# A change to a kernel

A Trainium2 kernel in Tile. Each change is traced through the code before it is run; then its result is given, and at the end why.

## The inputs

From the reference program:

~~~python
D_MODEL = 2048
BATCH = 1
SEQ = 1024
DEPTH = 1
D_MIX = D_MODEL
POOL_WIDTH = D_MIX // 2
SSM_WIDTH = D_MIX - POOL_WIDTH
POOL_WINDOWS = (2, 4, 8, 16)
N_POOL_GROUPS = len(POOL_WINDOWS)
POOL_GROUP = POOL_WIDTH // N_POOL_GROUPS
SSM_GROUP = 16
N_SSM_GROUPS = SSM_WIDTH // SSM_GROUP
SSM_STATE = 64
PLE_DIM = 256
EPS = 1e-6
DT_MIN = 1e-3
DT_MAX = 1e-1
A_RE_MAX = -1e-4
kernel_name = "hybrid_pool_s5_parallel_heads"
_drawn_inputs = setup_inputs
def setup_inputs(seed: int = 0) -> dict:
    key = jax.random.key(seed)
    ks = jax.random.split(key, 20)
    f32 = jnp.float32
    n = lambda k, shape, s: jax.random.normal(k, shape, f32) * s
    x = jax.random.normal(ks[0], (BATCH, SEQ, D_MODEL), f32)
    p = jax.random.normal(ks[1], (DEPTH, BATCH, SEQ, PLE_DIM), f32)
    norm_gain = 1.0 + n(ks[2], (DEPTH, D_MODEL), 0.02)
    w_in = n(ks[3], (DEPTH, D_MODEL, 2 * D_MIX), D_MODEL ** -0.5)
    w_pool = n(ks[4], (DEPTH, N_POOL_GROUPS, POOL_GROUP, POOL_GROUP), POOL_GROUP ** -0.5)
    pool_scale = 1.0 + n(ks[5], (DEPTH, POOL_WIDTH), 0.02)
    a_re = -0.5 + n(ks[6], (DEPTH, N_SSM_GROUPS, SSM_STATE), 0.01)
    a_im = (math.pi * jnp.arange(SSM_STATE, dtype=f32))[None, None, :] + n(
        ks[7], (DEPTH, N_SSM_GROUPS, SSM_STATE), 0.01)
    log_dt = jax.random.uniform(ks[8], (DEPTH, N_SSM_GROUPS), f32,
                                math.log(DT_MIN), math.log(DT_MAX))
    b_scale = (2.0 * SSM_GROUP) ** -0.5
    b_re = n(ks[9], (DEPTH, N_SSM_GROUPS, SSM_STATE, SSM_GROUP), b_scale)
    b_im = n(ks[10], (DEPTH, N_SSM_GROUPS, SSM_STATE, SSM_GROUP), b_scale)
    c_scale = SSM_STATE ** -0.5
    c_re = n(ks[11], (DEPTH, N_SSM_GROUPS, SSM_GROUP, SSM_STATE), c_scale)
    c_im = n(ks[12], (DEPTH, N_SSM_GROUPS, SSM_GROUP, SSM_STATE), c_scale)
    d_skip = n(ks[13], (DEPTH, SSM_WIDTH), 1.0)
    w_glu = n(ks[14], (DEPTH, SSM_WIDTH, 2 * SSM_WIDTH), SSM_WIDTH ** -0.5)
    w_out = n(ks[15], (DEPTH, D_MIX, D_MODEL), D_MIX ** -0.5)
    w_ple = n(ks[16], (DEPTH, PLE_DIM, D_MODEL), PLE_DIM ** -0.5)
    w_ple_gate = n(ks[17], (DEPTH, D_MODEL, D_MODEL), D_MODEL ** -0.5)
    final_gain = 1.0 + n(ks[18], (D_MODEL,), 0.02)
    return {"x": x, "p": p, "norm_gain": norm_gain, "w_in": w_in, "w_pool": w_pool,
            "pool_scale": pool_scale, "a_re": a_re, "a_im": a_im, "log_dt": log_dt,
            "b_re": b_re, "b_im": b_im, "c_re": c_re, "c_im": c_im, "d_skip": d_skip,
            "w_glu": w_glu, "w_out": w_out, "w_ple": w_ple, "w_ple_gate": w_ple_gate,
            "final_gain": final_gain}
def setup_inputs(seed=0):
    import zlib
    import numpy as np
    out = dict(_drawn_inputs(seed))
    spreads = {}
    factors = {'norm_gain': 5.666,
     'pool_scale': 22.026,
     'a_re': 64.0,
     'a_im': 41.92,
     'log_dt': 42.184,
     'b_re': 58.896,
     'b_im': 58.88,
     'c_re': 59.28,
     'c_im': 58.264,
     'final_gain': 8.054,
     'p': 7.946,
     'w_ple': 7.938,
     'w_ple_gate': 8.0}
    for name, (base, spread) in spreads.items():
        noise = np.random.default_rng([zlib.crc32(name.encode()), seed]).standard_normal(out[name].shape)
        drawn = base * np.exp(spread * noise) if base else spread * noise
        out[name] = __import__('jax').numpy.asarray(drawn.astype(out[name].dtype))
    for name, factor in factors.items():
        out[name] = (out[name] * factor).astype(out[name].dtype)
    return out
~~~

## The kernel

This version passes the check below. Parts that the changes do not touch are left out, as marked.

~~~python
from contextlib import ExitStack
import concourse.bass as bass
import concourse.tile as tile
from concourse import mybir
from concourse._compat import with_exitstack
from concourse.masks import make_identity
F32 = mybir.dt.float32
F32R = mybir.dt.float32r
I32 = mybir.dt.int32
AF = mybir.ActivationFunctionType
ALU = mybir.AluOpType
PSUM = bass.MemoryType.PSUM
DRAM = bass.MemoryType.DRAM
P = 128
L = 1024
HT = 512
D = 2048
KD = D // P
W = 1024
KW = W // P
G = 64
N = 64
C = 16
T = 8
NC = L // T
EPS = 1e-6
A_RE_MAX = -1e-4
MAGIC = 12582912.0
NW = 6
@with_exitstack
def hybrid_trunk(ctx: ExitStack, tc: tile.TileContext, x, p, norm_gain, w_in, w_pool, pool_scale,
                 a_re, a_im, log_dt, b_re, b_im, c_re, c_im, d_skip, w_glu, w_out, w_ple,
                 w_ple_gate, final_gain, out):
    nc = tc.nc
    sp = nc.sync
    dve = nc.vector
    act = nc.scalar
    pool = nc.gpsimd
    pe = nc.tensor
    x = x[0]
    p = p[0, 0]
    out = out[0]
    w_in = w_in[0].rearrange("(k p) c -> p k c", p=P)
    w_pool = w_pool[0]
# ... lines 45 to 48 left out
    cst = ctx.enter_context(tc.tile_pool(name="cst", bufs=1))
    s_p = ctx.enter_context(tc.tile_pool(name="s_p", bufs=32))
    q_p = ctx.enter_context(tc.tile_pool(name="q_p", bufs=2))
    r_p = ctx.enter_context(tc.tile_pool(name="r_p", bufs=3))
    w_p = ctx.enter_context(tc.tile_pool(name="w_p", bufs=NW))
    st_p = ctx.enter_context(tc.tile_pool(name="st_p", bufs=11))
    mm_p = ctx.enter_context(tc.tile_pool(name="mm_p", bufs=4, space=PSUM))
    aux_p = ctx.enter_context(tc.tile_pool(name="aux_p", bufs=4, space=PSUM))
    dr = ctx.enter_context(tc.tile_pool(name="dr", bufs=1, space=DRAM))
    ctx.enter_context(tc.manual_schedule())
    xT_d = dr.tile([D, L], F32, name="xT_d")
    u_d = dr.tile([W, T, NC], F32, name="u_d")
    g_d = dr.tile([W, T, NC], F32, name="g_d")
    sg_d = dr.tile([W, L], F32, name="sg_d")
    pg_d = dr.tile([W, L], F32, name="pg_d")
    ya_d = dr.tile([W, L], F32, name="ya_d")
    h_d = dr.tile([D, L], F32, name="h_d")
    B_d = dr.tile([P, G, P], F32, name="B_d")
    L_d = dr.tile([P, G, P], F32, name="L_d")
    K_d = dr.tile([G * C * P + P], F32, name="K_d")
    def st(dt=F32, shape=(P, HT), name="st"):
        return st_p.tile(list(shape), dt, tag="st", name=name)
    def slot(name):
        return s_p.tile([P, 2, HT], F32R, tag="S", name=name)
    def aux(name="aux"):
        return aux_p.tile([P, HT], F32, tag="aux", name=name)
    def f(ap):
        return ap.bitcast(F32)
    def tt(eng, o, a, b, op):
        eng.tensor_tensor(out=o, in0=a, in1=b, op=op)
    def ts(eng, o, a, s1, op0, s2=None, op1=None):
        if op1 is None:
            eng.tensor_scalar(out=o, in0=a, scalar1=s1, scalar2=None, op0=op0)
        else:
            eng.tensor_scalar(out=o, in0=a, scalar1=s1, scalar2=s2, op0=op0, op1=op1)
    def stt(o, a, s, b, op0, op1):
        dve.scalar_tensor_tensor(out=o, in0=a, scalar=s, in1=b, op0=op0, op1=op1)
    par = st(name="par")[0:40, 0:P]
    sp.dma_start(out=par[0:16], in_=norm_gain[0].rearrange("(k p) -> k p", p=P))
    sp.dma_start(out=par[16:32], in_=final_gain.rearrange("(k p) -> k p", p=P))
    sp.dma_start(out=par[32:40], in_=pool_scale[0].rearrange("(k p) -> k p", p=P))
    ident = cst.tile([P, P], F32, name="ident")
    make_identity(nc, ident)
    ones = cst.tile([P, P], F32, name="ones")
    dve.memset(ones, 1.0)
    inv = cst.tile([P, 16], F32, name="inv")
    for i in range(16):
        pool.memset(inv[:, i:i + 1], 1.0 / (i + 1))
    sgn = cst.tile([P, 2], F32, name="sgn")
    pool.memset(sgn[0:64, 0:1], -1.0)
    pool.memset(sgn[64:128, 0:1], 1.0)
    pool.memset(sgn[0:64, 1:2], 1.0)
    pool.memset(sgn[64:128, 1:2], -1.0)
    mhalf = cst.tile([P, 4], F32, name="mhalf")
    pool.memset(mhalf, -0.5)
    AR = cst.tile([P, 64], F32, name="AR")
    AI = cst.tile([P, 64], F32, name="AI")
    AR2 = cst.tile([P, 64], F32, name="AR2")
    AI2 = cst.tile([P, 64], F32, name="AI2")
    tA = cst.tile([P, 64], F32, name="tA")
    tB = cst.tile([P, 64], F32, name="tB")
    dT = cst.tile([16, G], F32, name="dT")
    parT = cst.tile([P, 40], F32, name="parT")
    mask = cst.tile([P, T], F32, name="mask")
    mk = st(name="mk")[0:T, 0:P]
    pool.memset(mk, 0.0)
    for i in range(T):
        pool.memset(mk.rearrange("p (c i) -> p c i", i=T)[0:T - i, :, i], 1.0)
    rstd = cst.tile([P, L], F32, tag="rs", name="rstd")
    ssq = cst.tile([P, 2, 4, 8], F32, name="ssq")
    rs4 = cst.tile([P, 2, 4], F32, name="rs4")
    chunks = []
    steps = []
    def chunk(ap, nk):
        chunks.append({"ap": ap, "nk": nk, "raw": None, "last": None})
        return len(chunks) - 1
    def step(ch, kk, mats, pre=(), post=()):
        chunks[ch]["last"] = len(steps)
        steps.append({"ch": ch, "kk": kk, "mats": mats, "pre": list(pre), "post": list(post),
                      "w": None, "nw": 1, "dur": 1.28 * len(mats)})
    def wide_step(ch, mats, post=()):
        if ch is not None:
            chunks[ch]["last"] = len(steps)
        steps.append({"ch": ch, "kk": None, "mats": mats, "pre": [], "post": list(post),
                      "w": None, "nw": 0 if ch is None else 2, "dur": 0.64 * len(mats)})
    acts = {}
    banks = {}
    bg = []
    clock = [0.0, 0.0]
    late = []
    def store(o, i, n=1):
        late.append([n, o, i])
    def emit_stores(every=False):
        for e in list(late):
            e[0] -= 1
            if e[0] < 0 or every:
                late.remove(e)
                sp.dma_start(out=e[1], in_=e[2])
    def load(c):
        ch = chunks[c]
        ch["raw"] = r_p.tile([P, 4, P], F32, tag="raw", name="raw")
        o = ch["raw"][:, 0:ch["nk"]]
        if len(ch["ap"].shape) == 2:
            o = o.rearrange("p a c -> p (a c)")
        sp.dma_start(out=o, in_=ch["ap"])
    def split(s):
        sd = steps[s]
        if sd["ch"] is None:
            return
        if sd["kk"] is None:
            raw = chunks[sd["ch"]]["raw"].rearrange("p a c -> p (a c)")
            sd["w"] = split_wide(raw)
            return
        raw = chunks[sd["ch"]]["raw"][:, sd["kk"]:sd["kk"] + 2]
        w = w_p.tile([P, 2, 2, P], F32R, tag="w", name="w")
        act.copy(out=w[:, 0], in_=raw)
        tt(dve, w[:, 1], raw, f(w[:, 0]), ALU.subtract)
        sd["w"] = w
    def split_wide(raw):
        hi, lo = (w_p.tile([P, 2, 2, P], F32R, tag="w", name="w").rearrange(
            "p a b c -> p (a b c)") for _ in range(2))
        act.copy(out=hi, in_=raw)
        tt(dve, lo, raw, f(hi), ALU.subtract)
        return hi, lo
    def run_mats(s):
        sd = steps[s]
        w = sd["w"]
        if sd["kk"] is None:
            for key, new, ak, cols, wk, start, stop in sd["mats"]:
                if start:
                    banks[key] = new()
                hi, lo = w or acts[wk]
                a = acts[ak]
                for j, (ai, b) in enumerate(((0, hi), (0, lo), (1, hi))):
                    pe.matmul(out=banks[key], lhsT=a[:, ai, cols], rhs=b, start=start and j == 0,
                              stop=stop and j == 2)
            return
        for key, ks, start, stop in sd["mats"]:
            if start:
                banks[key] = mm_p.tile([P, HT], F32, tag="mm", name="mm")
        for i in range(2):
            for j, (wi, ai) in enumerate(((0, 0), (0, 1), (1, 0))):
                for key, ks, start, stop in sd["mats"]:
                    a = acts[ks[i]]
                    pe.matmul(out=banks[key], lhsT=w[:, wi, i], rhs=a[:, ai],
                              start=start and i == 0 and j == 0, stop=stop and i == 1 and j == 2)
    SA = 4
    state = {"split": 0, "load": 0}
    def emit_loads():
        while state["load"] < len(chunks):
            c = state["load"]
            if c >= 3 and chunks[c - 3]["last"] >= state["split"]:
                return
            load(c)
            state["load"] += 1
    def emit(s):
        emit_loads()
        emit_stores()
        while (state["split"] <= min(s + SA, len(steps) - 1)
               and sum(d["nw"] for d in steps[s:state["split"] + 1]) <= NW):
            split(state["split"])
            state["split"] += 1
        sd = steps[s]
        for fn in sd["pre"]:
            fn()
        while clock[1] <= clock[0]:
            for g in list(bg):
                if next(g, "end") == "end":
                    bg.remove(g)
            clock[1] += 2.56
        run_mats(s)
        clock[0] += sd["dur"]
        for fn in sd["post"]:
            fn()
        sd["w"] = None
    def block(wap, ks, halves, akey, bkey, post):
        n = len(ks)
        for c0 in range(0, n, 4):
            nk = min(4, n - c0)
            ch = chunk(wap[:, c0:c0 + nk], nk)
            for kk in range(0, nk, 2):
                k = c0 + kk
                mats = [((bkey, h), [(akey(ks[k + i]), h) for i in range(2)], k == 0, k + 2 == n)
                        for h in halves]
                last = k + 2 == n
                step(ch, kk, mats, post=[(lambda h=h: post(h)) for h in halves] if last else ())
    xq = {}
    def x_load(h, j):
        if h and j < 6:
            xq[h, j] = s_p.tile([P, 4, 256], F32, tag="S", name="xs")
        else:
            if j % 4 == 0 or (h and j == 6):
                xq["t"] = q_p.tile([P, 4, 4, 256], F32, tag="Q", name="xq")
            xq[h, j] = xq["t"][:, j % 4]
        sp.dma_start(out=xq[h, j],
                     in_=x[h * HT:(h + 1) * HT, j * 256:(j + 1) * 256].rearrange(
                         "(t q) c -> q t c", q=P))
    def x_proc(h, j):
        xr = xq.pop((h, j))
        for d in range(2):
            k = 2 * j + d
            b = aux()
            for i in range(4):
                pe.transpose(b[:, i * P:(i + 1) * P], xr[:, i, d * P:(d + 1) * P], ident)
            xt = st(name="xt")
            act.copy(out=xt, in_=b)
            sl = slot("hn")
            acts[("hn", k), h] = sl
            ts(dve, sl[:, 0], xt, parT[:, k:k + 1], ALU.mult)
            stt(sl[:, 1], xt, parT[:, k:k + 1], f(sl[:, 0]), ALU.mult, ALU.subtract)
            store(xT_d[k * P:(k + 1) * P, h * HT:(h + 1) * HT], xt, 2)
        junk = st(name="junk")
        for i in range(4):
            act.activation(out=junk[:, 0:256], in_=xr[:, i], func=AF.Square,
                           accum_out=ssq[:, h, i, j:j + 1])
    def x_rstd_a(h):
        dve.tensor_reduce(out=rs4[:, h], in_=ssq[:, h], axis=mybir.AxisListType.X, op=ALU.add)
        ts(dve, rs4[:, h], rs4[:, h], 1.0 / D, ALU.mult, EPS, ALU.add)
        tt(pool, rs4[:, h], rs4[:, h], mhalf, ALU.pow)
    def x_rstd_d(h):
        dg = st(name="dg")
        for i in range(4):
            ts(dve, dg[:, i * P:(i + 1) * P], ident, rs4[:, h, i:i + 1], ALU.mult)
        xq["dg", h] = dg
    def x_rstd_b(h):
        b = aux()
        dg = xq.pop(("dg", h))
        for i in range(4):
            pe.matmul(out=b[:, i * P:(i + 1) * P], lhsT=ones, rhs=dg[:, i * P:(i + 1) * P],
                      start=True, stop=True)
        act.copy(out=rstd[:, h * HT:(h + 1) * HT], in_=b)
    def rs(h):
        return rstd[:, h * HT:(h + 1) * HT]
    def u_post(mb):
        def post(h):
            o = st(name="u")
            b = banks.pop((("u", mb), h))
            tt(dve, o.rearrange("p (t k) -> p k t", t=T), b.rearrange("p (k t) -> p k t", t=T),
               rs(h).rearrange("p (k t) -> p k t", t=T), ALU.mult)
            store(u_d[mb * P:(mb + 1) * P, :, h * 64:(h + 1) * 64],
                  o.rearrange("p (t k) -> p t k", t=T))
        return post
    def gate_post(nm, mb, dst):
        def post(h):
            a = st(name="ga")
            b = banks.pop(((nm, mb), h))
            tt(dve, a, b, rs(h), ALU.mult)
            s = st(name="gs")
            act.activation(out=s, in_=a, func=AF.Sigmoid)
            tt(pool if nm == "sg" else dve, s, s, a, ALU.mult)
            store(dst[mb * P:(mb + 1) * P, h * HT:(h + 1) * HT], s, 2)
        return post
    def hn_key(k):
        return ("hn", k)
    ALLK = list(range(KD))
    def in_cols(col):
        return w_in[:, :, col * P:(col + 1) * P]
    NH = 3
    for h in range(2):
        for c0 in range(0, KD, 4):
            chs = [chunk(in_cols(16 + mb)[:, c0:c0 + 4], 4) for mb in range(NH)]
            order = [(kk, mb) for kk in (0, 2) for mb in range(NH)]
            if c0 in (4, 8):
                order.sort(key=lambda a: a[1])
            for kk, mb in order:
                k = c0 + kk
                step(chs[mb], kk, [((("u", mb), h), [(("hn", k), h), (("hn", k + 1), h)],
                                    k == 0, k + 2 == KD)],
                     post=[lambda mb=mb, h=h: u_post(mb)(h)] if k + 2 == KD else ())
    for j in range(8):
        at = max(0, 3 * j - 4)
        steps[at]["pre"].append(lambda j=j: x_proc(0, j))
    for j in range(8):
        at = 3 * j + 3
        steps[at]["pre"].insert(0, lambda j=j: x_load(1, j))
        steps[at + 13]["pre"].append(lambda j=j: x_proc(1, j))
    steps[18]["pre"].append(lambda: x_rstd_a(0))
    steps[20]["pre"].append(lambda: x_rstd_d(0))
    steps[21]["pre"].append(lambda: x_rstd_b(0))
    steps[39]["pre"].append(lambda: x_rstd_a(1))
    steps[41]["pre"].append(lambda: x_rstd_d(1))
    steps[42]["pre"].append(lambda: x_rstd_b(1))
    for mb in range(NH, KW):
        block(in_cols(16 + mb), ALLK, (0, 1), hn_key, ("u", mb), u_post(mb))
    pr = {}
    def wait(n):
        for _ in range(n):
            yield
    def both(*gens):
        gens = list(gens)
        while gens:
            gens = [g for g in gens if next(g, "end") != "end"]
            yield
    def ss_prep():
        qa = q_p.tile([P, 4096], F32, tag="Q", name="qa")
        qb = q_p.tile([P, 4096], F32, tag="Q", name="qb")
        PR = qa[:, 0:576].rearrange("p (i g) -> p i g", i=9)
        PI = qa[:, 576:1152].rearrange("p (i g) -> p i g", i=9)
# ... lines 347 to 355 left out
        for j in range(2):
            sp.dma_start(out=nav[:, 0, j], in_=a_re[0])
            sp.dma_start(out=nav[:, 1, j], in_=a_im[0])
        sp.dma_start(out=na[0:64, 256:272], in_=d_skip[0].rearrange("(g c) -> g c", c=C))
        sp.dma_start(out=tmp[:, 0], in_=log_dt[0].partition_broadcast(P))
        nb = qb[0:64, 0:2048].rearrange("g (q c) -> g q c", c=C)
        for r, src in enumerate((b_re, b_im)):
            sp.dma_start(out=qb[0:64, r * 1024:(r + 1) * 1024],
                         in_=src[0].rearrange("g n c -> g (n c)"))
        yield
# ... lines 366 to 368 left out
        for r in range(2):
            pe.transpose(b[:, r * 64:(r + 1) * 64], na[0:64, r * 128:(r + 1) * 128],
                         ident[0:64, 0:64])
        pe.transpose(b[0:16, 128:192], na[0:64, 256:272], ident[0:64, 0:64])
        LR, LI, DT, MG, AN, K_, R_, E_, S_, CO, QR, QI, X1, X2 = (tmp[:, i] for i in range(1, 15))
        dve.tensor_copy(out=dT, in_=b[0:16, 128:192])
        ts(dve, LR, b[:, 0:64], A_RE_MAX, ALU.min)
        dve.tensor_copy(out=LI, in_=b[:, 64:128])
        for j in range(2):
            b = aux()
            for c in range(8):
                pe.transpose(b[:, c * 64:(c + 1) * 64], nb[:, :, 8 * j + c], ident[0:64, 0:64])
            bv = b.rearrange("p (c g) -> p g c", c=8)
            sl = slice(8 * j, 8 * j + 8)
            act.copy(out=pr["L1"][:, :, sl], in_=bv)
            dve.tensor_copy(out=pr["L2"][0:64, :, sl], in_=bv[64:128])
            dve.tensor_copy(out=pr["L2"][64:128, :, sl], in_=bv[0:64])
            yield
        def exp(o, a):
            ts(pool, R_, a, -87.0, ALU.max, 88.0, ALU.min)
            ts(pool, K_, R_, 1.4426950408889634, ALU.mult, MAGIC, ALU.add)
            ts(pool, K_, K_, MAGIC, ALU.subtract)
            for v in (-0.693359375, 2.12194440e-4):
                ts(pool, E_, K_, v, ALU.mult)
                tt(pool, R_, R_, E_, ALU.add)
            c = [1.0, 1.0, 1 / 2, 1 / 6, 1 / 24, 1 / 120, 1 / 720, 1 / 5040]
            ts(pool, E_, R_, c[7], ALU.mult)
            for i in range(6, 0, -1):
                ts(pool, E_, E_, c[i], ALU.add)
                tt(pool, E_, E_, R_, ALU.mult)
            ts(pool, K_, K_, 127.0, ALU.add, 8388608.0, ALU.mult)
            pool.tensor_copy(out=S_.bitcast(I32), in_=K_)
            ts(pool, E_, E_, 1.0, ALU.add)
            tt(pool, o, E_, S_, ALU.mult)
        tt(pool, X1, LR, LR, ALU.mult)
        tt(pool, X2, LI, LI, ALU.mult)
        tt(pool, X1, X1, X2, ALU.add)
        exp(DT, tmp[:, 0])
        yield from wait(4)
        dve.reciprocal(out=X1, in_=X1)
        tt(pool, X2, LR, DT, ALU.mult)
        exp(MG, X2)
        yield from wait(4)
        tt(pool, AN, LI, DT, ALU.mult)
        ts(pool, K_, AN, 0.15915494309189535, ALU.mult, MAGIC, ALU.add)
        ts(pool, K_, K_, MAGIC, ALU.subtract)
        for v in (-6.28125, -0.0019350051879882812, -3.019915981956753e-07):
# ... lines 416 to 461 left out
        def bc(v):
            return v.unsqueeze(2).to_broadcast([P, G, C])
# ... lines 464 to 472 left out
    def bc4(v, g0):
        return v[:, g0:g0 + 4].unsqueeze(2).to_broadcast([P, 4, T, C])
    def pw(v, g0, i0):
        return v[:, i0:i0 + T, g0:g0 + 4].rearrange("p i g -> p g i").unsqueeze(3).to_broadcast(
            [P, 4, T, C])
# ... lines 478 to 503 left out
        sp.dma_start(out=K_d[G * C * P:].unsqueeze(0), in_=z[0:1, 0:P])
# ... lines 505 to 563 left out
    V = {}
    def u_rows(dst, g0):
        sp.dma_start(out=dst.rearrange("p (g k) -> p g k", g=4),
                     in_=u_d.rearrange("(g c) t k -> (c t) g k", c=C)[:, g0:g0 + 4])
    def ss_v():
        for i in range(2):
            V[i] = q_p.tile([P, 64, 64], F32, tag="Q", name="V")
        tiles = {}
        def ld(g0):
            if g0 < G:
                bt = st(name="vb")
                ut = st(name="vu")
                sp.dma_start(out=bt.rearrange("p (g m) -> p g m", g=4), in_=B_d[:, g0:g0 + 4])
                u_rows(ut, g0)
                tiles[g0] = bt, ut
        ld(0)
        yield
        ld(4)
        yield
        for g0 in range(0, G, 4):
            ld(g0 + 8)
            bt, ut = tiles.pop(g0)
            b = aux()
            for i in range(4):
                pe.matmul(out=b[:, i * P:(i + 1) * P], lhsT=bt[:, i * P:(i + 1) * P],
                          rhs=ut[:, i * P:(i + 1) * P], start=True, stop=True)
            n = 0
            bv = b.rearrange("p (c e k) -> p c e k", c=2, e=2)
            for e in range(2):
                for r in range(2):
                    for hf in range(2):
                        o = V[hf][e * 64:e * 64 + 64, :, r * 32 + g0 // 2:r * 32 + g0 // 2 + 2]
                        i = bv[r * 64:r * 64 + 64, :, e, hf * 64:hf * 64 + 64]
                        if n % 2:
                            dve.tensor_copy(out=o.rearrange("p k c -> p c k"), in_=i)
                        else:
                            act.copy(out=o.rearrange("p k c -> p c k"), in_=i)
                        n += 1
            yield
    def cmul(eng, cur, prev, ar, ai, t1, t2):
        tt(eng, t1, prev, ar, ALU.mult)
        n = len(prev.shape)
        a, b = ("p (r c) -> p r c", 1) if n == 2 else ("p k (r c) -> p k r c", 2)
        sw = prev.rearrange(a, r=2)
        sw = sw[:, ::-1] if n == 2 else sw[:, :, ::-1]
        tt(eng, t2.rearrange(a, r=2), sw, ai.rearrange(a, r=2), ALU.mult)
        tt(eng, cur, cur, t1, ALU.add)
        tt(eng, cur, cur, t2, ALU.add)
    def bulk(eng, cur, prev):
        n = cur.shape[1]
        t1 = st(name="t1")[:, 0:n * 64].rearrange("p (k c) -> p k c", c=64)
        t2 = st(name="t2")[:, 0:n * 64].rearrange("p (k c) -> p k c", c=64)
        cmul(eng, cur, prev, AR.unsqueeze(1).to_broadcast([P, n, 64]),
             AI.unsqueeze(1).to_broadcast([P, n, 64]), t1, t2)
    def ss_scan():
        for j in range(8):
            v = V[j // 4][:, (j % 4) * 16:(j % 4) * 16 + 16]
            bulk(pool if j % 2 else dve, v[:, 1::2], v[:, 0::2])
            yield
        yield
        for k in range(3, NC, 2):
            prev = V[(k - 2) // 64][:, (k - 2) % 64]
            cur = V[k // 64][:, k % 64]
            cmul(dve, cur, prev, AR2, AI2, tA, tB)
            if k % 16 == 15:
                a = k - 15
                v = V[a // 64]
                a %= 64
                if a:
                    bulk(pool, v[:, a:a + 16:2], v[:, a - 1:a + 14:2])
                else:
                    bulk(pool, v[:, 2:16:2], v[:, 1:14:2])
                    if k > 64:
                        bulk(pool, v[:, 0:1], V[0][:, 63:64])
            if k % 4 == 3:
                yield
        yield
    def ss_y():
        tiles = {}
        def ld(g0):
            if g0 >= G:
                return
            lt, ttl, ut, sv = (st(name=nm) for nm in ("yl", "yt", "yu", "ys"))
            sp.dma_start(out=lt.rearrange("p (g m) -> p g m", g=4), in_=L_d[:, g0:g0 + 4])
            kr = K_d[g0 * C * P:]
            sp.dma_start(out=ttl.rearrange("p (g m) -> p g m", g=4),
                         in_=bass.AP(tensor=kr.tensor, offset=kr.offset,
                                     ap=[[C, P], [C * P, 4], [1, P]]))
            u_rows(ut, g0)
            tiles[g0] = lt, ttl, ut, sv
        def mask_t(g0):
            lt, tr, ut, sv = tiles[g0]
            tm = st(name="ytm")
            tt(pool, tm.rearrange("p (g c i) -> p g i c", g=4, i=T),
               tr.rearrange("p (g i c) -> p g i c", g=4, i=T),
               mask.unsqueeze(1).unsqueeze(3).to_broadcast([P, 4, T, C]), ALU.mult)
            tiles[g0] = lt, tm, ut, sv
        def shift(g0):
# ... lines 662 to 666 left out
            for e in range(2):
                dve.memset(sv[:, e, :, 0:1], 0.0)
                for r in range(2):
                    for hf in range(2):
# ... lines 671 to 674 left out
                        if n % 2:
                            dve.tensor_copy(out=o, in_=i)
                        else:
                            act.copy(out=o, in_=i)
                        n += 1
        ld(0)
        shift(0)
        yield
        mask_t(0)
        yield
        for g0 in range(0, G, 4):
            lt, ttl, ut, sv = tiles.pop(g0)
            b = aux()
            for i in range(4):
                o = b[:, i * P:(i + 1) * P]
                pe.matmul(out=o, lhsT=ttl[:, i * P:(i + 1) * P], rhs=ut[:, i * P:(i + 1) * P],
                          start=True, stop=False)
                pe.matmul(out=o, lhsT=lt[:, i * P:(i + 1) * P], rhs=sv[:, i * P:(i + 1) * P],
                          start=False, stop=True)
            del lt, ttl, ut, sv
            ld(g0 + 4)
            shift(g0 + 4)
            q = st(name="yq")
            act.activation(out=q, in_=b, func=AF.Square)
            c0 = 1.5957691216057308
            ts(dve, q, q, c0 * 0.044715, ALU.mult, c0, ALU.add)
            tt(dve, q, q, b, ALU.mult)
            act.activation(out=q, in_=q, func=AF.Sigmoid)
            tt(dve, q, q, b, ALU.mult)
            store(g_d.rearrange("(g c) t k -> (c t) g k", c=C)[:, g0:g0 + 4],
                  q.rearrange("p (g k) -> p g k", g=4))
            yield
            if g0 + 4 < G:
                mask_t(g0 + 4)
            yield
    def ssm():
        yield from ss_prep()
        yield from both(ss_b(), ss_l())
        yield
        yield from ss_v()
        yield from ss_scan()
        yield from ss_y()
    steps[40]["pre"].append(lambda: bg.append(ssm()))
    for mb in range(KW):
        block(in_cols(24 + mb), ALLK, (0, 1), hn_key, ("sg", mb), gate_post("sg", mb, sg_d))
    for mb in range(KW):
        block(in_cols(8 + mb), ALLK, (0, 1), hn_key, ("pg", mb), gate_post("pg", mb, pg_d))
    pw_t = {}
    def pool_start(gi):
        pw_t["f", gi] = q_p.tile([P, 4, L], F32, tag="Q", name="pf")
    def v_post(mb):
        def post(h):
            if ("f", mb // 2) not in pw_t:
                pool_start(mb // 2)
            b = banks.pop((("pi", mb), h))
            v = pw_t["f", mb // 2][:, mb % 2, h * HT:(h + 1) * HT]
            tt(dve, v, b, rs(h), ALU.mult)
        return post
    def pool_win(gi, m):
        ft = pw_t["f", gi]
# ... lines 735 to 739 left out
        while sh < w:
            dst = ft[:, 2 + i % 2]
            tt(pool, dst[:, sh:], src[:, sh:], src[:, :L - sh], ALU.add)
            pool.tensor_copy(out=dst[:, 0:sh], in_=src[:, 0:sh])
            src = dst
# ... lines 745 to 752 left out
        if m == 0:
            pw_t["r", gi] = q_p.tile([P, 2, 2, L], F32R, tag="Q", name="pd")
        o = pw_t["r", gi]
        for h in range(2):
            act.copy(out=o[:, m, 0, h * HT:(h + 1) * HT], in_=dst[:, h * HT:(h + 1) * HT])
            tt(dve, o[:, m, 1, h * HT:(h + 1) * HT], dst[:, h * HT:(h + 1) * HT],
               f(o[:, m, 0, h * HT:(h + 1) * HT]), ALU.subtract)
            acts[("pd", 2 * gi + m), h] = o[:, m, :, h * HT:(h + 1) * HT]
            yield
    pgt = {}
    def pg_load(mb):
        for h in range(2):
            pgt[mb, h] = st(name="pgt")
            sp.dma_start(out=pgt[mb, h], in_=pg_d[mb * P:(mb + 1) * P, h * HT:(h + 1) * HT])
    def ya_post(mb):
        def post(h):
            b = banks.pop((("pm", mb), h))
            g = pgt.pop((mb, h))
            stt(g, b, parT[:, 32 + mb:33 + mb], g, ALU.mult, ALU.mult)
            store(ya_d[mb * P:(mb + 1) * P, h * HT:(h + 1) * HT], g)
        return post
    def in_block(mb, halves=(0, 1)):
        block(in_cols(mb), ALLK, halves, hn_key, ("pi", mb), v_post(mb))
        if 1 in halves:
            steps[-1]["post"].append(lambda: bg.append(pool_win(mb // 2, mb % 2)))
    def pool_mm(gi):
        for m in range(2):
            mb = 2 * gi + m
            s0 = len(steps)
            wv = w_pool[gi].rearrange("(k q) c -> q k c", q=P)[:, :, m * P:(m + 1) * P]
            block(wv, [2 * gi, 2 * gi + 1], (0, 1), lambda k: ("pd", k), ("pm", mb), ya_post(mb))
            steps[s0 - 1]["pre"].append(lambda mb=mb: pg_load(mb))
# ... lines 785 to 794 left out
    pool_mm(0)
    i_last0 = len(steps)
    in_block(2, (1,))
    in_block(3, (1,))
    i_last1 = len(steps)
    ygt = {}
    def gT_load(ct, h):
        t = st(name="gt")
        sp.dma_start(out=t.rearrange("p (t k) -> p t k", t=T),
                     in_=g_d[ct * P:(ct + 1) * P, :, h * 64:(h + 1) * 64])
        ygt[ct, h] = t
    def gT_split(ct, h):
        t = ygt.pop((ct, h)).rearrange("p (t k) -> p t k", t=T)[:, ::-1]
        sl = slot("g")
        acts[("g", ct), h] = sl
        hi = sl[:, 0].rearrange("p (k t) -> p t k", t=T)
        lo = sl[:, 1].rearrange("p (k t) -> p t k", t=T)
        act.copy(out=hi, in_=t)
        tt(dve, lo, t, f(hi), ALU.subtract)
    def glu_post_b(j):
        def post(h):
            b = banks.pop((("gb", j), h))
            s = st(name="sb")
            act.activation(out=s, in_=b, func=AF.Sigmoid)
            tt(pool, s, s, ygt.pop(("sg", j, h)), ALU.mult)
            ygt["s", j, h] = s
        return post
    def glu_post_a(j):
        def post(h):
            a = banks.pop((("ga", j), h))
            s = ygt.pop(("s", j, h))
            tt(dve, s, a, s, ALU.mult)
            sl = slot("yb")
            acts[("yb", j), h] = sl
            act.copy(out=sl[:, 0], in_=s)
            tt(dve, sl[:, 1], s, f(sl[:, 0]), ALU.subtract)
        return post
    def sg_load(j, h):
        ygt["sg", j, h] = st(name="sgt")
        sp.dma_start(out=ygt["sg", j, h], in_=sg_d[j * P:(j + 1) * P, h * HT:(h + 1) * HT])
    GK = list(range(KW))
    def glu(j, halves):
        s0 = len(steps)
        block(w_glu[:, :, W + j * P:W + (j + 1) * P], GK, halves, lambda k: ("g", k), ("gb", j),
              glu_post_b(j))
        block(w_glu[:, :, j * P:(j + 1) * P], GK, halves, lambda k: ("g", k), ("ga", j),
              glu_post_a(j))
        for h in halves:
            steps[s0]["pre"].append(lambda h=h: sg_load(j, h))
# ... lines 844 to 854 left out
        at = i_last0 - 8 + 3 * i // 2
# ... lines 856 to 858 left out
    def ya_load(ct, h):
        yat[ct, h] = st(name="yat")
        sp.dma_start(out=yat[ct, h], in_=ya_d[ct * P:(ct + 1) * P, h * HT:(h + 1) * HT])
    def ya_split(ct, h):
        t = yat.pop((ct, h))
        if h == 0:
            if ct % 4 == 0:
                yat["q", ct // 4] = q_p.tile([P, 4, 2, HT], F32R, tag="Q", name="yaq")
            sl = yat["q", ct // 4][:, ct % 4]
        else:
            sl = slot("ya")
        acts[("ya", ct), h] = sl
        act.copy(out=sl[:, 0], in_=t)
        tt(dve, sl[:, 1], t, f(sl[:, 0]), ALU.subtract)
# ... lines 873 to 876 left out
    def xt_load(mb, h):
        xtl[mb, h] = st(name="xtl")
        sp.dma_start(out=xtl[mb, h], in_=xT_d[mb * P:(mb + 1) * P, h * HT:(h + 1) * HT])
    def h_post(mb):
        def post(h):
            b = banks.pop((("h", mb), h))
            t = xtl.pop((mb, h))
            tt(dve, t, b, t, ALU.add)
            store(h_d[mb * P:(mb + 1) * P, h * HT:(h + 1) * HT], t)
        return post
    YK = [("ya", k) for k in range(KW)] + [("yb", k) for k in range(KW)]
    def o_block(mb, halves):
        block(w_out[:, :, mb * P:(mb + 1) * P], YK, halves, lambda k: k, ("h", mb), h_post(mb))
        for h in halves:
            steps[-3]["pre"].append(lambda h=h: xt_load(mb, h))
    i_c = len(steps)
    for h in range(2):
        for mb in range(3):
# ... lines 895 to 898 left out
    for mb in range(3, KD - 3):
# ... lines 900 to 902 left out
        for mb in range(KD - 3, KD):
# ... lines 904 to 906 left out
    def h_load(k, h):
        hl[k, h] = st(name="hl")
        sp.dma_start(out=hl[k, h], in_=h_d[k * P:(k + 1) * P, h * HT:(h + 1) * HT])
    def h_split(k, h):
        t = hl.pop((k, h))
        sl = slot("h")
        acts[("h", k), h] = sl
        act.copy(out=sl[:, 0], in_=t)
        tt(dve, sl[:, 1], t, f(sl[:, 0]), ALU.subtract)
    def p_load(k, h):
        hl["p", k, h] = st(name="pl")
        sp.dma_start(out=hl["p", k, h].rearrange("q (t c) -> q t c", t=4),
                     in_=p[h * HT:(h + 1) * HT, k * P:(k + 1) * P].rearrange(
                         "(t q) c -> q t c", q=P))
    def p_proc(k, h):
        t = hl.pop(("p", k, h))
        b = aux()
        for i in range(4):
            pe.transpose(b[:, i * P:(i + 1) * P], t[:, i * P:(i + 1) * P], ident)
        sl = slot("p")
        acts[("p", k), h] = sl
        act.copy(out=sl[:, 0], in_=b)
        tt(dve, sl[:, 1], b, f(sl[:, 0]), ALU.subtract)
    fin = {}
    o4 = cst.tile([P, 2, 4], F32, name="o4")
    CG = 4
    GW = D // CG
    def fg_load():
        t = cst.tile([P, L], F32, tag="rs", name="fg")
        sp.dma_start(out=t, in_=final_gain[0:L].partition_broadcast(P))
        fin["fg"] = [t[:, 0:GW], t[:, GW:]] + [st(name="fg") for _ in range(2)]
        for i in range(2):
            sp.dma_start(out=fin["fg"][2 + i],
                         in_=final_gain[L + i * GW:L + (i + 1) * GW].partition_broadcast(P))
    def nat(h, tb):
        return fin["nat", h][tb // 2][:, tb % 2]
    def hs_pre(k, h):
        hs = st(name="hs")
        a = acts[("h", k), h]
        tt(pool, hs, f(a[:, 0]), f(a[:, 1]), ALU.add)
        fin["hs", k, h] = hs
    def back(k, h):
        if k == 0:
            fin["nat", h] = [q_p.tile([P, 2, D], F32, tag="Q", name="nat") for _ in range(2)]
        hs = fin.pop(("hs", k, h))
        if k % 4 == 0:
            fin["b"] = [aux("bk") for _ in range(4)]
        for tb in range(4):
            pe.transpose(fin["b"][tb][:, (k % 4) * P:(k % 4 + 1) * P],
                         hs[:, tb * P:(tb + 1) * P], ident)
    def back_copy(cg, h):
        for tb in range(4):
            o = nat(h, tb)[:, cg * GW:(cg + 1) * GW]
            if tb % 2:
                dve.tensor_copy(out=o, in_=fin["b"][tb])
            else:
                act.copy(out=o, in_=fin["b"][tb])
        del fin["b"]
    def sig(cg, h, tb):
        s = fin["s", tb] = st(name="sig")
        act.activation(out=s, in_=banks.pop(("dg", cg, h, tb)), func=AF.Sigmoid)
    def join(cg, h, tb):
        s = fin["s", tb]
        tt(dve, s, banks.pop(("dp", cg, h, tb)), s, ALU.mult)
        o = nat(h, tb)[:, cg * GW:(cg + 1) * GW]
        tt(dve, o, s, o, ALU.add)
    def squares(cg, h, tb):
        o = nat(h, tb)[:, cg * GW:(cg + 1) * GW]
        act.activation(out=fin.pop(("s", tb)), in_=o, func=AF.Square,
                       accum_out=ssq[:, h, tb, cg:cg + 1])
        if not (h and cg == CG - 1):
            tt(pool, o, o, fin["fg"][cg], ALU.mult)
    def norm(h, tb):
        r = o4[:, h, tb:tb + 1]
        dve.tensor_reduce(out=r, in_=ssq[:, h, tb, 0:CG], axis=mybir.AxisListType.X, op=ALU.add)
        ts(dve, r, r, 1.0 / D, ALU.mult, EPS, ALU.add)
        tt(pool, r, r, mhalf[:, 0:1], ALU.pow)
        return r
    def final(h):
        for tb in range(4):
            r = norm(h, tb)
            for j in range(2):
                o = nat(h, tb)[:, j * 1024:(j + 1) * 1024]
                if j:
                    act.activation(out=o, in_=o, func=AF.Identity, scale=r)
                else:
                    ts(dve, o, o, r, ALU.mult)
            store(out[h * HT + tb * P:h * HT + (tb + 1) * P], nat(h, tb))
            yield
    def last(tb):
        h, n = 1, nat(1, tb)
        r = norm(h, tb)
# ... lines 999 to 1006 left out
    def wide(cg, h):
        return w_ple_gate[:, :, cg * GW:(cg + 1) * GW]
    def tok(tb):
        return slice(tb * P, (tb + 1) * P)
    def mm():
        return mm_p.tile([P, HT], F32, tag="mm", name="mm")
    def embed(cg, h):
        for k in range(2):
            wide_step(chunk(w_ple[:, k, cg * GW:(cg + 1) * GW], 4),
                      [(("dp", cg, h, tb), aux, (("p", k), h), tok(tb), None, k == 0, k == 1)
                       for tb in range(4)])
    for h in range(2):
        for cg in range(CG):
            s0 = len(steps)
            if h and cg == CG - 1:
                break
            for k in range(KD):
                wide_step(chunk(w_ple_gate[:, k, cg * GW:(cg + 1) * GW], 4),
                          [(("dg", cg, h, tb), mm, (("h", k), h), tok(tb), None, k == 0,
                            k == KD - 1) for tb in range(4)],
                          post=[lambda tb=tb, cg=cg, h=h: sig(cg, h, tb) for tb in range(4)]
                          if k == KD - 1 else ())
            embed(cg, h)
            steps[-1]["post"].extend([lambda tb=tb, cg=cg, h=h: join(cg, h, tb)
                                      for tb in range(4)])
            at = s0 + (9 if h and cg == 0 else 2)
            for i in range(4):
                k = 4 * cg + i
                steps[at + i]["pre"].append(lambda k=k, h=h: hs_pre(k, h))
                steps[at + i + 1]["pre"].append(lambda k=k, h=h: back(k, h))
            steps[at + 5]["pre"].append(lambda cg=cg, h=h: back_copy(cg, h))
    i_e = len(steps)
    cg = CG - 1
    for tb in range(4):
        for c0 in range(0, KD, 4):
            wide_step(None, [(("dg", cg, 1, tb), mm, (("h", c0 + i), 1), tok(tb), ("wl", c0 + i),
                              c0 + i == 0, c0 + i == KD - 1) for i in range(4)],
                      post=[lambda tb=tb: sig(cg, 1, tb), lambda tb=tb: join(cg, 1, tb), lambda tb=tb: squares(cg, 1, tb),
                            lambda tb=tb: last(tb)][:4 if tb else 1] if c0 == 12 else ())
        if tb == 0:
            embed(cg, 1)
            steps[-1]["post"].extend([lambda: join(cg, 1, 0), lambda: squares(cg, 1, 0),
                                      lambda: last(0)])
    for i in range(4):
        k = 4 * cg + i
# ... lines 1052 to 1059 left out
    def wl_load(k):
        wl[k] = st(name="wlr")
        sp.dma_start(out=wl[k], in_=w_ple_gate[:, k, cg * GW:])
    def wl_split(k):
        raw = wl.pop(k)
        if k < 14:
            sl = slot("wl")
            hi, lo = sl[:, 0], sl[:, 1]
        elif k == 14:
            hi, lo = st(F32R, name="wlh"), st(F32R, name="wll")
        else:
            acts["wl", k] = split_wide(raw)
            return
        acts["wl", k] = hi, lo
        act.copy(out=hi, in_=raw)
        tt(dve, lo, raw, f(hi), ALU.subtract)
    i_d1 = i_d + 18 * CG
    for k in range(KD):
        at = i_d1 + 2 + 3 * k if k < 14 else i_d1 + 48 + 2 * (k - 14)
        steps[at]["pre"].append(lambda k=k: wl_load(k))
        steps[min(at + 3, i_e) if k < 15 else i_e]["pre"].append(lambda k=k: wl_split(k))
    steps[i_d + 6]["pre"].append(fg_load)
    steps[i_d1 + 2]["pre"].append(lambda: bg.append(final(0)))
    for k in range(2):
        steps[i_c2 + 4 * k]["pre"].append(lambda k=k: p_load(k, 0))
        steps[i_c2 + 4 * k + 3]["pre"].append(lambda k=k: p_proc(k, 0))
    for k in range(KD):
        at = i_c2 + 8 + k if k < 6 else i_c2 + 24 + 1 + k
        steps[at]["pre"].append(lambda k=k: h_load(k, 0))
        steps[at + 3]["pre"].append(lambda k=k: h_split(k, 0))
    for k in range(2):
        steps[i_d1 - 12 + 2 * k]["pre"].append(lambda k=k: p_load(k, 1))
        steps[i_d1 - 9 + 2 * k]["pre"].append(lambda k=k: p_proc(k, 1))
    for k in range(KD):
        at = i_d + 10 + 3 * k if k < 14 else i_d1 - 13 + (k - 14) * 2
        steps[at]["pre"].append(lambda k=k: h_load(k, 1))
        steps[at + 2]["pre"].append(lambda k=k: h_split(k, 1))
    for j in range(2):
        x_load(0, j)
    b0 = aux()
    pe.transpose(b0[:, 0:40], par, ident[0:40, 0:40])
    pe.transpose(b0[:, 40:48], mk, ident[0:T, 0:T])
    dve.tensor_copy(out=parT, in_=b0[:, 0:40])
    dve.tensor_copy(out=mask, in_=b0[:, 40:48])
    emit_loads()
    for j in range(2, 8):
        x_load(0, j)
    for s in range(len(steps)):
        emit(s)
    assert not bg, "state-space work left over"
    emit_stores(True)
_INS = ["x", "p", "norm_gain", "w_in", "w_pool", "pool_scale", "a_re", "a_im", "log_dt", "b_re",
        "b_im", "c_re", "c_im", "d_skip", "w_glu", "w_out", "w_ple", "w_ple_gate", "final_gain"]
_OUTS = [((1, 1024, 2048), "float32")]
def kernel(**inputs):
    import numpy as _np
    import concourse.bacc as _bacc
    import concourse.tile as _tile
    from concourse import mybir as _mybir
    from concourse.bass_utils import run_bass_kernel_spmd as _run
    nc = _bacc.Bacc("TRN2", target_bir_lowering=False, num_devices=1)
    arrays, args = {}, []
    for name in _INS:
        a = _np.ascontiguousarray(inputs[name])
        arrays[f"in_{name}_dram"] = a
        args.append(nc.dram_tensor(f"in_{name}_dram", a.shape, _mybir.dt.from_np(a.dtype),
                                   kind="ExternalInput").ap())
    for i, (shape, dtype) in enumerate(_OUTS):
        dt = _mybir.dt.from_np(_np.dtype(dtype))
        args.append(nc.dram_tensor(f"out_{i}_dram", shape, dt, kind="ExternalOutput").ap())
    with _tile.TileContext(nc) as tc:
        hybrid_trunk(tc, *args)
    r = _run(nc, [arrays], core_ids=[0])
    got = tuple(r.results[0][f"out_{i}_dram"] for i in range(len(_OUTS)))
    return got[0]
~~~

## The check

Each version is built for the chip and then run in the instruction-level simulator with its race detector on. The run must end, and the outputs must be finite and agree with the reference within bounds. A version can fail by a data race, a semaphore race, a deadlock, NaN or inf, wrong values, a read of memory that it has not written, or a refusal by the build. The simulator fills memory that was never written with NaN and refuses most reads of bytes that still belong to an earlier tile. Tile gives a tile its slot at its first write; tiles of one tag take their slots in the order in which the code first writes them, while other ready work may be reordered; a deadlock over slots is found when the kernel is built.

## Change 1, to the kernel above

~~~diff
--- before.py
+++ after.py
@@ -26,6 +26,7 @@
 EPS = 1e-6
 A_RE_MAX = -1e-4
 MAGIC = 12582912.0
+X0, X1, X2 = 4, 6, 8
 NW = 6
 @with_exitstack
 def hybrid_trunk(ctx: ExitStack, tc: tile.TileContext, x, p, norm_gain, w_in, w_pool, pool_scale,
@@ -83,10 +84,6 @@
             eng.tensor_scalar(out=o, in0=a, scalar1=s1, scalar2=s2, op0=op0, op1=op1)
     def stt(o, a, s, b, op0, op1):
         dve.scalar_tensor_tensor(out=o, in0=a, scalar=s, in1=b, op0=op0, op1=op1)
-    par = st(name="par")[0:40, 0:P]
-    sp.dma_start(out=par[0:16], in_=norm_gain[0].rearrange("(k p) -> k p", p=P))
-    sp.dma_start(out=par[16:32], in_=final_gain.rearrange("(k p) -> k p", p=P))
-    sp.dma_start(out=par[32:40], in_=pool_scale[0].rearrange("(k p) -> k p", p=P))
     ident = cst.tile([P, P], F32, name="ident")
     make_identity(nc, ident)
     ones = cst.tile([P, P], F32, name="ones")
@@ -206,6 +203,11 @@
         emit_stores()
         while (state["split"] <= min(s + SA, len(steps) - 1)
                and sum(d["nw"] for d in steps[s:state["split"] + 1]) <= NW):
+            ch = steps[state["split"]]["ch"]
+            if ch is not None and ch >= state["load"]:
+                emit_loads()
+                if ch >= state["load"]:
+                    break
             split(state["split"])
             state["split"] += 1
         sd = steps[s]
@@ -244,7 +246,7 @@
                      in_=x[h * HT:(h + 1) * HT, j * 256:(j + 1) * 256].rearrange(
                          "(t q) c -> q t c", q=P))
     def x_proc(h, j):
-        xr = xq.pop((h, j))
+        xr = xq[h, j]
         for d in range(2):
             k = 2 * j + d
             b = aux()
@@ -257,6 +259,8 @@
             ts(dve, sl[:, 0], xt, parT[:, k:k + 1], ALU.mult)
             stt(sl[:, 1], xt, parT[:, k:k + 1], f(sl[:, 0]), ALU.mult, ALU.subtract)
             store(xT_d[k * P:(k + 1) * P, h * HT:(h + 1) * HT], xt, 2)
+    def x_sq(h, j):
+        xr = xq.pop((h, j))
         junk = st(name="junk")
         for i in range(4):
             act.activation(out=junk[:, 0:256], in_=xr[:, i], func=AF.Square,
@@ -303,31 +307,47 @@
     ALLK = list(range(KD))
     def in_cols(col):
         return w_in[:, :, col * P:(col + 1) * P]
-    NH = 3
+    def u_raw(mb):
+        o = xq["u", mb] = st(name="u")
+        dve.tensor_copy(out=o.rearrange("p (t k) -> p k t", t=T),
+                        in_=banks.pop((("u", mb), 0)).rearrange("p (k t) -> p k t", t=T))
+    def u_scale(mb):
+        o = xq.pop(("u", mb))
+        ov = o.rearrange("p (t k) -> p t k", t=T)
+        tt(dve, ov, ov, rs(0).rearrange("p (k t) -> p t k", t=T), ALU.mult)
+        store(u_d[mb * P:(mb + 1) * P, :, 0:64], ov)
+    NH = 4
+    first = {}
     for h in range(2):
         for c0 in range(0, KD, 4):
-            chs = [chunk(in_cols(16 + mb)[:, c0:c0 + 4], 4) for mb in range(NH)]
-            order = [(kk, mb) for kk in (0, 2) for mb in range(NH)]
+            cols = [in_cols(16 + mb)[:, c0:c0 + 4] for mb in range(NH)]
             if c0 in (4, 8):
-                order.sort(key=lambda a: a[1])
-            for kk, mb in order:
+                chs = {(kk, mb): (c, kk) for mb in range(NH)
+                       for c in [chunk(cols[mb], 4)] for kk in (0, 2)}
+            else:
+                chs = {(kk, mb): (chunk(cols[mb][:, kk:kk + 2], 2), 0) for kk in (0, 2)
+                       for mb in range(NH)}
+            for kk, mb in chs:
                 k = c0 + kk
-                step(chs[mb], kk, [((("u", mb), h), [(("hn", k), h), (("hn", k + 1), h)],
-                                    k == 0, k + 2 == KD)],
-                     post=[lambda mb=mb, h=h: u_post(mb)(h)] if k + 2 == KD else ())
-    for j in range(8):
-        at = max(0, 3 * j - 4)
-        steps[at]["pre"].append(lambda j=j: x_proc(0, j))
-    for j in range(8):
-        at = 3 * j + 3
-        steps[at]["pre"].insert(0, lambda j=j: x_load(1, j))
-        steps[at + 13]["pre"].append(lambda j=j: x_proc(1, j))
-    steps[18]["pre"].append(lambda: x_rstd_a(0))
-    steps[20]["pre"].append(lambda: x_rstd_d(0))
-    steps[21]["pre"].append(lambda: x_rstd_b(0))
-    steps[39]["pre"].append(lambda: x_rstd_a(1))
-    steps[41]["pre"].append(lambda: x_rstd_d(1))
-    steps[42]["pre"].append(lambda: x_rstd_b(1))
+                first.setdefault((h, k // 2), len(steps))
+                last = k + 2 == KD
+                step(*chs[kk, mb], [((("u", mb), h), [(("hn", k), h), (("hn", k + 1), h)],
+                                     k == 0, last)],
+                     post=[lambda mb=mb, h=h: u_post(mb)(h) if h else u_raw(mb)] if last else ())
+    for (h, j), at in first.items():
+        at = max(1, at - X1)
+        if h or j:
+            steps[at]["pre"].append(lambda h=h, j=j: x_proc(h, j))
+        steps[at + 1]["pre"].append(lambda h=h, j=j: x_sq(h, j))
+        if h or j >= X0:
+            steps[max(1, at - X2)]["pre"].append(lambda h=h, j=j: x_load(h, j))
+    for h in range(2):
+        at = first[h, 7] - X1 + 3
+        steps[at]["pre"].append(lambda h=h: x_rstd_a(h))
+        steps[at + 2]["pre"].append(lambda h=h: x_rstd_d(h))
+        steps[at + 4]["pre"].append(lambda h=h: x_rstd_b(h))
+    for mb in range(NH):
+        steps[max(first[1, 0], first[0, 7] - X1 + 8) + mb]["pre"].append(lambda mb=mb: u_scale(mb))
     for mb in range(NH, KW):
         block(in_cols(16 + mb), ALLK, (0, 1), hn_key, ("u", mb), u_post(mb))
     pr = {}
@@ -1094,16 +1114,20 @@
         at = i_d + 10 + 3 * k if k < 14 else i_d1 - 13 + (k - 14) * 2
         steps[at]["pre"].append(lambda k=k: h_load(k, 1))
         steps[at + 2]["pre"].append(lambda k=k: h_split(k, 1))
-    for j in range(2):
+    x_load(0, 0)
+    par = st(name="par")[0:40, 0:P]
+    sp.dma_start(out=par[0:16], in_=norm_gain[0].rearrange("(k p) -> k p", p=P))
+    sp.dma_start(out=par[16:32], in_=final_gain.rearrange("(k p) -> k p", p=P))
+    sp.dma_start(out=par[32:40], in_=pool_scale[0].rearrange("(k p) -> k p", p=P))
+    emit_loads()
+    for j in range(1, X0):
         x_load(0, j)
     b0 = aux()
     pe.transpose(b0[:, 0:40], par, ident[0:40, 0:40])
     pe.transpose(b0[:, 40:48], mk, ident[0:T, 0:T])
     dve.tensor_copy(out=parT, in_=b0[:, 0:40])
     dve.tensor_copy(out=mask, in_=b0[:, 40:48])
-    emit_loads()
-    for j in range(2, 8):
-        x_load(0, j)
+    x_proc(0, 0)
     for s in range(len(steps)):
         emit(s)
     assert not bg, "state-space work left over"
~~~

### Trace

1. Hunks in order.
 - Constants `X0, X1, X2 = 4, 6, 8`.
 - The `par` tile (tag st) and its three DMAs move to the end, after `x_load(0, 0)`.
 - `emit` gains a guard before `split`: if the chunk is not loaded, call `emit_loads`, and break if it is still not loaded.
 - `x_proc` reads `xq[h, j]` without popping. The squares into `ssq` move to `x_sq`, which pops.
 - `u_raw` copies the mm bank to an st tile and `u_scale` multiplies it later. `NH` goes from 3 to 4.
 - Chunks of nk=2 appear for c0 = 0 and 12. A `first` table places x_load, x_proc, x_sq and the rstd calls.
 - The tail issues x_load(0,0..3) and x_proc(0,0) before the loop. Tags touched are Q (2), S (32), st (11), mm (4), aux (4), raw (3) and w (6).

2. Step numbers. Each h has 8 k-pairs × 4 mb = 32 steps. For c0=0: pair 0 at 0, pair 1 at 4. For c0=4, mb-major with kk inner: pair 2 at 8, pair 3 at 9. For c0=8: 16 and 17. For c0=12: 24 and 28. h=1 adds 32, so `first[1,6]` = 56 and `first[1,7]` = 60.

3. x_proc goes to max(1, at−6), x_sq one later and x_load 8 before x_proc. For h=0: procs at 1, 2, 3, 10, 11, 18, 22 for j=1..7; loads at 2, 3, 10, 14 for j=4..7. For h=1: procs at 26, 30, 34, 35, 42, 43, 50, 54; loads at 18, 22, 26, 27, 34, 35, 42, 46. Every load is emitted before its proc, and every proc before its squares.

4. New split guard and chunks. Can `split` touch a chunk whose `raw` is None? `if ch >= state["load"]: break` stops it. Must step s itself be split before `run_mats(s)`? At step s all chunks with last use below s are free once their splits are emitted. With 3 raw slots, chunk c needs `chunks[c-3]["last"] < state["split"]`, and chunk c-3 ends before chunk c is first used. The inner `emit_loads` reaches c, so the guard does not break on the current step. Four w tiles ahead plus the current one fit NW = 6. This holds.

5. mm banks. h=0 opens four banks; `u_raw` at the posts of 28..31 pops each. h=1 opens its four at 32..35, each behind a DVE read already emitted. Four slots suffice. u_scale sits at max(32, 22+8) = 32, so 32..35; rstd for h=0 is written by `x_rstd_b(0)` at 22+7 = 29. The squares end at 23, and rstd_a is at 25. The write precedes the read. In-place `ov` multiply on an SBUF tile has legal operands.

6. S slots. h=0 hn tiles take 16. At step 35, h=1 hn tiles for j=0..3 take 8 and the xs tiles for j=2..5 take 4: 28. At 43: 16+12+2 = 30. At 54: 32, with all xs tiles read by step 44. No overrun.

7. Head and tail. `par` is written by three DMAs before `pe.transpose(b0[:, 0:40], par, ...)`, and `parT` is copied before `x_proc(0, 0)`. `mk` and `ident` come earlier. This closes.

8. Q slots. x_load(0,0..3) share one Q tile and x_load(0,4..7) a second. Both are finished by x_sq(0,7) at step 23. The third x tile comes from `if j % 4 == 0 or (h and j == 6)`, so x_load(1,6) at step 42 allocates Q, and x_load(1,7) at 46 writes the same tile. Before the change these loads stood at 21 and 24.

9. Who else takes Q? `steps[40]["pre"].append(lambda: bg.append(ssm()))` is unchanged. clock[0] grows 1.28 per step and clock[1] 2.56 per background call, so ss_prep's first segment is emitted at step 40, or at 41 if rounding slips. It contains `sp.dma_start(out=qb[0:64, ...])` before its first `yield`. So qb holds a slot before x_load(1,6) is emitted.

10. Is qa also written by then, and how long do both live? Lines 347 to 355, which place `tmp`, `na`, L1 and L2, are left out. Sizes help: nb needs 2048 columns of qb, `tmp` has at least 15×64 = 960 columns, L1 and L2 about 1024 each. That is 5056 against 4096 for one tile, if they live in qa and qb. Could they live elsewhere? Visible pools use 128+32+6+12+22 = 200 KiB, plus about 7 KiB of cst, against about 208 KiB usable as the Trainium skill's SBUF page gives it. Another 4 KiB tile does not fit, S is taken by hn, and an st tile has 512 columns. So both qa and qb carry work written in the first segments (40 to about 46).

11. Case A: qa and qb both written before 42. x_load(1,6) waits for one to be released. PR and PI lie in qa, tmp and the powers are used after `yield from wait(4)` twice, and B/L building follows. The first segment after one wait is about step 50+8 = 58. Those instructions stand on DVE, Pool and ACT behind x_proc(1,6) at step 50. x_proc(1,6) needs the DMA: its PE transposes wait for it, then `act.copy` and DVE `ts` wait for PE. ScalarE and VectorE are strict FIFO queues per the PSUM page of the Trainium skill. The DMA waits for a qa/qb reader that stands behind an instruction waiting for the DMA. That is a cycle. Also x_load(1,6) blocks the SP stream, so weight chunks queued behind it stop too.

12. Case B: x_load(1,6) gets the second slot because qa is first written later. Then the qa write at 42 to 46 waits for x_sq(1,7) at 55, while that writer sits on its engine ahead of x_proc(1,7) at 54. Again a cycle. Only a layout with qa untouched until after 55, and everything in qb, would escape, and the column sum is against it.

13. Remaining place: rstd for h=1. at = 60−6+3 = 57, so rstd_a 57, rstd_d 59, rstd_b at 61. But `u_post(0)(1)` is the post of step 60, and reads `rs(1)`, columns 512..1023 of rstd. The write at step 61's pre is later in the program. Nothing else fills those bytes, since rstd is a bufs=1 tile whose h=0 half alone is written. mb=0 would therefore read never-written memory. For h=0 step 29 precedes u_scale at 32, so only h=1 is hit.

14. Ranking. Two faults stand: the Q-slot cycle at step 42 and the unwritten read at step 60. The slot cycle is found when the kernel is built, before step 60 runs. It rests in part on the inferred layout of qa and qb; the unwritten read rests on printed lines only, and would show if the cycle did not exist. The forecast is a deadlock first.

Verdict before the run: it deadlocks (chance of passing: 2 in 100).

### Result

The version deadlocked.

~~~text
DeadlockException: Deadlock detected!
Tile xq_1040 (needed by I-1041, InstDMACopy from kernel.py::245) is waiting for a slot of tag 'Q' of pool 'q_p' (bufs=2); all of that tag's slots are held by qa_989, qb_990.
If the tiles on a line above must be live at the same time, raise bufs= for their tag or give some of them another tag.
  line 1154, in kernel: with _tile.TileContext(nc) as tc:
~~~

## Trying a fix

Steps 8 to 11 found it: xq_1040 is the tile of x_load(1,6) at step 42, the DMA I-1041, and qa_989 and qb_990 hold both Q slots. Step 13's late rstd half is mended too. All second-half squares must precede step 40.

~~~diff
--- before.py
+++ after.py
@@ -336,5 +336,5 @@
                      post=[lambda mb=mb, h=h: u_post(mb)(h) if h else u_raw(mb)] if last else ())
     for (h, j), at in first.items():
-        at = max(1, at - X1)
+        at = 3 * j + 16 if h else max(1, at - X1)
         if h or j:
             steps[at]["pre"].append(lambda h=h, j=j: x_proc(h, j))
@@ -343,5 +343,5 @@
             steps[max(1, at - X2)]["pre"].append(lambda h=h, j=j: x_load(h, j))
     for h in range(2):
-        at = first[h, 7] - X1 + 3
+        at = 40 if h else first[0, 7] - X1 + 3
         steps[at]["pre"].append(lambda h=h: x_rstd_a(h))
         steps[at + 2]["pre"].append(lambda h=h: x_rstd_d(h))
~~~

x_load(1,6) moves to step 26, after x_sq(0,7) at 23, and x_sq(1,7) to 38, before ssm starts. rstd_b(1) lands at 44, before the read at 60. S reaches 32 at step 37 with every xs tile already read; st holds under 11. The ssm clock is unchanged, so V and u_d timing should stay safe. The left-out preparation lines, and a hidden slot count there, remain the risk. Chance of passing: 88 in 100.

The patched version passed the check.

The run confirms that the patched version builds and passes in the simulator; it was not run on a chip. The patch cures the slot fault, with the `rstd` order mended alongside and not tested alone. For the slots alone its "must precede step 40" is too strong: of the second half only j=6 and j=7 use Q, and it is enough that for each request of Q, theirs and those of `qa` and `qb`, the slot comes free through work that does not wait for the request. It gives up deriving the second half's places from `first`, so its `hn` slots fill earlier.

## Why change 1 failed

`bufs=2` gives tag Q two slots, and under `manual_schedule` a request is safe only if a slot comes free through work that does not itself wait for the request. In the first kernel `x_load(1, 6)` stood at step 21 and the last reader, `x_proc(1, 7)`, at 37. Both came before `ssm` joined at step 40, so the state-space tiles found their slots free. In change 1 `x_load(1, 6)` asks at step 42, when `qa` and `qb` hold both slots. The message names these holders. That their last uses stand behind `x_proc(1, 6)` at step 50 is inferred from the waits in `ss_prep`, since part of its lines is left out.

On a chip. The build stops while the instructions are being ordered, so no program exists and nothing reaches a chip.

The trace in hindsight. The forecast of the trace was right. Steps 8, 9 and 11 decided it. The message confirms case A, which rested on left-out lines 347 to 355, and rules out case B of step 12.

Step 10 says "S is taken by hn". At step 40 of the failing version `hn` holds 16+8 = 24 of 32 slots and xs 2, so 6 are free at that moment. The 8 `hn` tiles of j=4..7 take those 6 and the 2 of xs by step 54. A state-space tile that lived on in S would have displaced one of them, so the words of step 10 hold.

The second fault, in step 13, is real by the code, but no run reached it. The patched version lacks it: `x_rstd_b(1)` comes at 40+4 = 44, well before `u_post(0)(1)` at 60.

To carry over. When a change moves a load to a later step, list every other user of its tag at the new step, and check that a slot comes free through work that does not itself wait for the load, directly or behind another instruction on its engine. Check also that each moved producer still precedes its first consumer by step number, with pre before post.
